# A change to a kernel

A Trainium2 kernel in Tile. Each change is traced through the code before it is run; then its result is given, and at the end why.

## The inputs

From the reference program:

~~~python
D_MODEL = 2048
BATCH = 1
SEQ = 256
DEPTH = 1
CTX_LEN = 256
GRID_W = 64
HEAD_DIM = 64
N_Q_HEADS = D_MODEL // (2 * HEAD_DIM)
N_KV_HEADS = N_Q_HEADS // 4
ATTN_WIDTH = N_Q_HEADS * HEAD_DIM
KV_WIDTH = N_KV_HEADS * HEAD_DIM
POOL_WINDOWS = (2, 4, 8, 16)
POOL_GROUPS = len(POOL_WINDOWS)
POOL_WIDTH = D_MODEL - ATTN_WIDTH
POOL_GROUP_DIM = POOL_WIDTH // POOL_GROUPS
MIX_WIDTH = ATTN_WIDTH + POOL_WIDTH
IN_WIDTH = ATTN_WIDTH + 2 * KV_WIDTH + POOL_WIDTH
D_FF = 4 * D_MODEL
WINDOW = 128
BLOCK = 128
ROPE_BASE = 10000.0
N_MOD = 6
EPS = 1e-6
NEG_INF = -1e30
HEAD_DIM_2 = 128
N_HEADS = 4
BRANCH_WIDTH = N_HEADS * HEAD_DIM_2
N_BRANCHES = 4
DIFF_DIM = HEAD_DIM_2 // 2
IDX_HEADS = 16
IDX_DIM = 64
TOPK_MAX = 256
DILATED_CONFIGS = ((128, 1), (512, 4), (2048, 16))
N_BUCKETS = 32
MAX_DISTANCE = 2048
BLOCK_Q = 128
RMS_EPS = 1e-6
N_BIAS_HEADS = 3 * N_HEADS
QKV_COLS = 3 * BRANCH_WIDTH
IN_OFFSETS = tuple(int(o) for o in np.cumsum(IN_SIZES)[:-1])
def setup_inputs(seed=0):
    out = dict(first_inputs(seed))
    for name, value in second_inputs(seed + 1).items():
        if name != "x":
            out[name + "_2"] = value
    return out
def setup_inputs(seed=0):
    import zlib
    import numpy as np
    out = dict(_drawn_inputs(seed))
    spreads = {}
    factors = {'ctx': 2.785,
     'norm_attn_w': 8.0,
     'norm_mlp_w': 4.705,
     'attn_sink': 8.0,
     'diff_lq1_2': 200.0,
     'diff_lk1_2': 6.645,
     'diff_lq2_2': 45.368,
     'diff_lk2_2': 14.811,
     'diff_subln_w_2': 4.587}
    for name, (base, spread) in spreads.items():
        noise = np.random.default_rng([zlib.crc32(name.encode()), seed]).standard_normal(out[name].shape)
        drawn = base * np.exp(spread * noise) if base else spread * noise
        out[name] = jnp.asarray(drawn.astype(out[name].dtype))
    for name, factor in factors.items():
        out[name] = (out[name] * factor).astype(out[name].dtype)
    return out
~~~

## The kernel

This version passes the check below. Parts that the changes do not touch are left out, as marked.

~~~python
from collections import deque
from contextlib import ExitStack
import concourse.bass as bass
import concourse.tile as tile
from concourse import mybir
from concourse._compat import with_exitstack
FP32 = mybir.dt.float32
F32R = mybir.dt.float32r
AF = mybir.ActivationFunctionType
OP = mybir.AluOpType
AX = mybir.AxisListType
PSUM = bass.MemoryType.PSUM
DRAM = bass.MemoryType.DRAM
D = 2048
T = 256
EPS = 1e-6
NEG = -1e30
LOWEST = -3e38
TAKEN = -3.4e38
RAW, RAW_EXTRA = 3, 2
CTX_AT = "u0"
FILL, ADA_IN, ADA_POOL, ADA_REST = 4, 10, 4, 1
KINDS3 = ("n", "v") * 7 + ("n", "n")
LP1, LAG, LAGK = 1.2, 3, 2
RATES = (1.2, 1.2, 1.2, 1.0)
C1_COS, C1_SIN, C1_SEL, C1_N = 0, 128, 256, 258
C2_TRI, C2_CNT, C2_CAUSAL, C2_SCORE, C2_N = 0, 256, 512, 768, 1024
Z0, GATE0, DSA0, IDXQ0, IDXK0, FOX0, FOXF0, DIFF0, DIL0 = 0, 2048, 10240, 11776, 12800, 12880, 14416, 14420, 15956
@with_exitstack
def two_blocks_kernel(ctx: ExitStack, tc: tile.TileContext, I, out: bass.AP):
    nc = tc.nc
    ctx.enter_context(tc.manual_schedule())
    V, S, G, PE = nc.vector, nc.scalar, nc.gpsimd, nc.tensor
    const = ctx.enter_context(tc.tile_pool(name="const", bufs=1))
    raw_p = ctx.enter_context(tc.tile_pool(name="raw", bufs=RAW))
    w_p = ctx.enter_context(tc.tile_pool(name="w", bufs=5))
    xr = ctx.enter_context(tc.tile_pool(name="xr", bufs=8))
    nat = ctx.enter_context(tc.tile_pool(name="nat", bufs=1))
    dram = ctx.enter_context(tc.tile_pool(name="scratch", bufs=1, space=DRAM))
    ps_p = ctx.enter_context(tc.tile_pool(name="ps", bufs=1, space=PSUM))
    banks = {"acc": 4, "ada": 1, "b": 3}
    def bank(shape, name="bk", tag="b"):
        return ps_p.tile(shape, FP32, tag=tag, name=name, bufs=banks[tag])
    def xtile(tag, dt=F32R, shape=(128, 4, 256)):
        return xr.tile(list(shape), dt, tag=tag, name="x" + tag)
    def act(out_, in_, func=AF.Copy, **kw):
        S.activation(out=out_, in_=in_, func=func, **kw)
    def sub_lo(lo, full, hi):
        V.tensor_tensor(out=lo, in0=full, in1=hi.bitcast(FP32), op=OP.subtract)
    def bc(ap, shape):
        return ap.to_broadcast(shape)
    hp, lp, cq = deque(), deque(), deque()
    ctx_on = [False]
    def step(q):
        while q:
            try:
                next(q[0])
                return True
            except StopIteration:
                q.popleft()
        return False
    lp_rate, due = [1.0], [0.0]
    def beside(w):
        due[0] += w
        while due[0] >= 1:
            due[0] -= 1
            step(lp)
    def tick():
        if not step(hp) and ctx_on[0]:
            step(cq)
        beside(lp_rate[0])
    def drain(q):
        while step(q):
            pass
    items, raws, units = [], {}, []
    state = dict(issued=0, up=0, uw=0, hold=None)
    AHEAD = 3
    extra = dict(pool=None, until=0, raw=0, part=0, main=0, sums=(0, 0))
    from_extra, with_issue = {}, {}
    w_units, wtiles = [], {}
    accs = {}
    after_item, g_part = {}, {}
    def add_w(name, parts, kt, n):
        i = len(items)
        items.append(("w", parts, kt, n))
        for h in range(2):
            units.append((i, h))
            w_units.append((i, h))
        return i
    def add_direct(kind, key, k, src):
        i = len(items)
        items.append((kind, key, k, src))
        units.append((i, 0))
        return i
    def issue():
        i = state["issued"]
        if i >= len(items):
            return
        home = None
        if i < extra["until"]:
            home = "raw" if not extra["raw"] else "part" if not extra["part"] and not (
                extra["sums"][0] <= i <= extra["sums"][1]) else None
        if home:
            extra[home] += 1
            from_extra[i] = home
            r = extra["pool"].tile([128, 2048], FP32, tag=home, name="raw", bufs=1)
        elif extra["main"] < RAW:
            extra["main"] += 1
            r = raw_p.tile([128, 2048], FP32, tag="raw", name="raw")
        else:
            return
        state["issued"] += 1
        it = items[i]
        if i in with_issue:
            with_issue.pop(i)()
        if it[0] == "w":
            _, parts, kt, n = it
            v = r[:, 0:kt * n].rearrange("p (k n) -> p k n", k=kt)
            for src, c0, c1 in parts:
                nc.sync.dma_start(v[:, :, c0:c1], src.rearrange("(k p) n -> p k n", p=128))
            raws[i] = v
        elif it[0] == "ak":
            raws[i] = r[:, 0:4 * it[3].shape[1]].rearrange("p (k n) -> p k n", k=4)
            nc.sync.dma_start(raws[i], it[3].rearrange("(k p) n -> p k n", p=128))
        else:
            raws[i] = r.rearrange("p (k n) -> p k n", k=4)
            nc.sync.dma_start(r, it[3])
    def prep():
        if state["up"] >= len(units):
            return
        i, h = units[state["up"]]
        state["up"] += 1
        it = items[i]
        while i not in raws:
            issue()
        r = raws[i]
        if it[0] == "w":
            _, parts, kt, n = it
            kh = kt // 2
            wh = w_p.tile([128, kh, n], F32R, tag="wh", name="wh")
            wl = w_p.tile([128, kh, n], F32R, tag="wl", name="wl")
            src = r[:, h * kh:(h + 1) * kh, :]
            act(wh, src)
            sub_lo(wl, src, wh)
            wtiles[i, h] = (wh, wl)
            state["uw"] += 1
            done = h == 1
        elif it[0] == "av":
            _, key, k, _ = it
            rf = r.rearrange("p k n -> p (k n)")
            c = cst[:, k, 0:1]
            new = key not in g_part
            if new:
                g_part[key] = extra["pool"].tile([128, 2048], FP32, tag="part", name="g_part", bufs=1)
            gp = g_part[key]
            for h_ in range(2):
                s_ = slice(1024 * h_, 1024 * h_ + 1024)
                if new:
                    V.tensor_scalar(gp[:, s_], rf[:, s_], c, None, op0=OP.mult)
                else:
                    V.scalar_tensor_tensor(out=gp[:, s_], in0=rf[:, s_], scalar=c, in1=gp[:, s_], op0=OP.mult, op1=OP.add)
            done = True
        else:
            kind, key, k, _ = it
            n_k = 4 if kind == "ak" else FILL if key == ("g", 5) else 16
            n = r.shape[2]
            if k == 0:
                accs[key] = bank([128, n], "adab", "ada")
            for j in range(4):
                PE.matmul(out=accs[key][32 * j:32 * j + 32, :], lhsT=cst[:, 4 * k + j if kind == "ak" else k, :],
                          rhs=r[:, j, :], start=k == 0, stop=k == n_k - 1 and key not in g_part)
            if k == n_k - 1:
                if key in g_part:
                    gp = g_part.pop(key)
                    for j in range(4):
                        PE.matmul(out=accs[key][32 * j:32 * j + 32, :], lhsT=ones[:, 0:32], rhs=gp[:, 512 * j:512 * j + 512],
                                  start=False, stop=True)
                rows = b1.tile([128, 512], FP32, tag="rows", name="rows", bufs=1)[:, 0:n]
                act(rows, accs.pop(key))
                after_item[key[0]](rows, *key[1:])
            done = True
        if done:
            raws.pop(i)
            extra[from_extra.get(i, "main")] -= 1
            issue()
    w_used = [0]
    def next_kind():
        return items[units[state["up"]][0]][0] if state["up"] < len(units) else None
    def ahead(n=AHEAD):
        while n and state["uw"] < min(w_used[0] + AHEAD, len(w_units)) and not (
                state["hold"] is not None and state["up"] >= state["hold"] and next_kind() != "w"):
            prep()
            n -= 1
    def take(i, h, n=AHEAD):
        w_used[0] += 1
        while (i, h) not in wtiles:
            prep()
        ahead(n)
        return wtiles.pop((i, h))
    def mm3(acc, xs, wh, wl, first, last):
        hi, lo = xs
        PE.matmul(out=acc, lhsT=hi, rhs=wh, start=first, stop=False)
        PE.matmul(out=acc, lhsT=hi, rhs=wl, start=False, stop=False)
        PE.matmul(out=acc, lhsT=lo, rhs=wh, start=False, stop=last)
    def use_item(i, k0, klast, pairs, ticks=True):
        kt = items[i][2]
        kh = kt // 2
        for h in range(2):
            wh, wl = take(i, h)
            for j in range(kh):
                k = k0 + h * kh + j
                for acc, lhs in pairs:
                    mm3(acc, lhs(k), wh[:, j], wl[:, j], k == 0, k == klast)
            if ticks:
                tick()
    def new_acc(n=512):
        return bank([128, n], "acc", "acc")
    def block(idx, lhs, n=512):
        a = [new_acc(n) for _ in range(2)]
        pairs = [(a[t], (lambda k, t=t: lhs(k, t))) for t in range(2)]
        k = 0
        total = sum(items[i][2] for i in idx)
        for i in idx:
            use_item(i, k, total - 1, pairs)
            k += items[i][2]
        return a
    def pair(order, lhs, before=None):
        acc = [[new_acc() for _ in range(2)] for _ in range(2)]
        n = max(g for _, g, _ in order)
        for e, g, i in order:
            if before:
                before(g)
            use_item(i, 4 * g, 4 * n + 3, [(acc[e][t], (lambda k, t=t: lhs(k, t))) for t in range(2)])
        return acc
    def lhs_of(hi, lo):
        def f(k, t):
            s = slice(t * 128, (t + 1) * 128)
            return hi[k // 4][:, k % 4, s], lo[k // 4][:, k % 4, s]
        return f
    def w_block(w, r0, c0, kts=16, n=512):
        return [add_w("w", [(w[r0 + 512 * g:r0 + 512 * (g + 1), c0:c0 + n], 0, n)], 4, n) for g in range(kts // 4)]
    w_ada, w_in, w_out = I["w_ada"][0], I["w_in"][0], I["w_out"][0]
    w_up, w_down = I["w_mlp_up"][0], I["w_mlp_down"][0]
    w_in2, w_out2 = I["w_in_2"][0], I["w_out_2"][0]
    w_br = I["w_branch_2"][0]
    COLS = {"q0": 0, "q1": 512, "kv": 1024, "u0": 1536, "u1": 2048}
    win_blk = {}
    GROUPS = ((0, 2), (2, 2), (4, 4), (8, 4), (12, 4))
    LAST = len(GROUPS) - 1
    def ada_k(chunk, g, k):
        k0, n = GROUPS[g]
        c = chunk * D + k0 * 128
        add_direct("ak", ("col", chunk, g), k, w_ada[512 * k:512 * (k + 1), c:c + n * 128])
    ada_q, KINDS = deque(), []
    for key, chunk in (("g", 2), ("mod", 4), ("mod", 3)):
        for k in range(16):
            ada_q.append(((key, chunk), k, w_ada[128 * k:128 * (k + 1), chunk * D:(chunk + 1) * D]))
            KINDS.append("a" + KINDS3[k])
    def ada_n(n):
        for _ in range(n):
            if ada_q:
                add_direct(KINDS.pop(0) if KINDS else "an", *ada_q.popleft())
    for k in range(4):
        ada_k(0, 0, k)
    for k in range(4):
        ada_k(1, 0, k)
    IN_ORDER = (("q0", "q1", "u0", "u1", "kv"),) * LAST + (("kv", "u0", "u1", "q0", "q1"),)
    for g, (k0, n) in enumerate(GROUPS):
        nxt = [(c, g + 1, k) for c in range(2) for k in range(4)] if g < LAST else []
        for nm in IN_ORDER[g]:
            win_blk[nm, g] = add_w("w", [(w_in[128 * k0:128 * (k0 + n), COLS[nm]:COLS[nm] + 512], 0, 512)], n, 512)
            for _ in range(2):
                if nxt:
                    ada_k(*nxt.pop(0))
                elif g == LAST and len(ada_q) > 48 - ADA_IN:
                    ada_n(1)
    wo_blk = {}
    def add_wo(n, g):
        wo_blk[n, g] = add_w("w", [(w_out[512 * g:512 * (g + 1), 512 * n:512 * n + 512], 0, 512)], 4, 512)
    for n in range(4):
        for g in (2, 3):
            add_wo(n, g)
            ada_n(ADA_POOL)
    for n in (0, 2):
        for g in (0, 1):
            for e in (0, 1):
                add_wo(n + e, g)
                ada_n(ADA_REST)
    assert not ada_q
    up_blk, down_blk, fill_unit = {}, {}, []
    for k in range(16):
        ada_q.append((("g", 5), k, w_ada[128 * k:128 * (k + 1), 5 * D:6 * D]))
    sums = [i for i, it in enumerate(items) if it[0] == "av"]
    extra["sums"] = (sums[0], sums[-1] + 12)
    KINDS.extend(["an"] * FILL + ["av"] * (16 - FILL))
    def wtile(w, r, c):
        return add_w("w", [(w[r:r + 512, c:c + 512], 0, 512)], 4, 512)
    LATE = tuple((e, g) for gs in ((0, 1, 2), (3,)) for e in (0, 1) for g in gs)
    BOTH = tuple((e, g) for g in range(4) for e in (0, 1))
    count = [0]
    for c in range(4):
        for n in range(4):
            up_blk[c, n] = []
            for e, g in BOTH if c + n == 0 else [] if c == 0 and n == 1 else [(0, g) for g in range(4)]:
                up_blk[c, n].append((e, g, wtile(w_up, 512 * g, c * 2048 + (n + e) * 512)))
                if c:
                    count[0] += 1
                    ada_n(count[0] % 2)
                elif n + g + e == 0:
                    fill_unit.append(len(units))
                    ada_n(FILL)
        for n in range(4):
            down_blk[c, n] = [wtile(w_down, c * 2048 + 512 * g, n * 512) for g in range(4)]
    assert not ada_q
    def pair_w(w, r0, c0, c1, order):
        return [(e, g, wtile(w, r0 + 512 * g, (c0, c1)[e])) for e, g in order]
    in2 = {}
    for nm, c0, nb in (("dsa", DSA0, 3), ("sm", 0, 0), ("idx", IDXQ0, 2), ("fox", FOX0, 3), ("diff", DIFF0, 3),
                       ("dil", DIL0, 3), ("z", Z0, 4)):
        if nm == "sm":
            in2["sm"] = [add_w("w", [(w_in2[:, IDXK0:IDXK0 + 80], 0, 80), (w_in2[:, FOXF0:FOXF0 + 4], 80, 84)], 16, 84)]
        else:
            if nm == "dsa":
                in2["dsa", 0] = pair_w(w_in2, 0, c0, c0 + 512, LATE)
            for j in range(2 if nm == "dsa" else 0, nb):
                in2[nm, j] = w_block(w_in2, 0, c0 + 512 * j)
    br_blk = {}
    for n in range(4):
        for b in range(4):
            in2["gate", b, n] = w_block(w_in2, 0, GATE0 + b * D + n * 512)
            br_blk[b, n] = [add_w("w", [(w_br[b, :, n * 512:(n + 1) * 512], 0, 512)], 4, 512)]
    wo2_blk = [pair_w(w_out2, 0, 0, 512, LATE), *(w_block(w_out2, 0, 512 * n) for n in (2, 3))]
    ident = const.tile([128, 128], FP32, name="ident")
    nc.sync.dma_start(ident, I["ident"])
    b1_stack = ctx.enter_context(ExitStack())
    b1 = b1_stack.enter_context(tc.tile_pool(name="b1", bufs=2, reuse_waits="tile"))
    def rows_of(dst, r0, nm, n):
        a = I[nm]
        S.dma_start(dst[r0:r0 + n, :], bass.AP(tensor=a.tensor, offset=a.offset, ap=[[128, n], [1, 128]]))
    crows = b1.tile([32, 128], FP32, name="crows", bufs=1)
    rows_of(crows, 0, "c", 16)
    rows_of(crows, 16, "c_ctx", 16)
    extra.update(pool=b1, until=up_blk[1, 0][0][2])
    for _ in range(2):
        issue()
    xn = nat.tile([128, 2, D], FP32, tag="n1", name="xn")
    cn = nat.tile([128, 2, D], FP32, tag="n2", name="cn")
    def load_x(t):
        def f():
            nc.sync.dma_start(xn[:, t], I["x"][0, t * 128:(t + 1) * 128, :])
        return f
    def load_ctx(t):
        def f():
            nc.sync.dma_start(cn[:, t], I["ctx"][0, t * 128:(t + 1) * 128, :])
        return f
    c1 = b1.tile([128, C1_N], FP32, name="c1", bufs=1)
    vrows = b1.tile([72, 128], FP32, name="vrows", bufs=1)
    brows = b1.tile([96, 128], FP32, name="brows", bufs=1)
    rows_of(brows, 0, "b_ada", 96)
    S.dma_start(c1, I["c1"])
    for r0, nm, n in ((0, "norm_attn_w", 16), (16, "norm_mlp_w", 16), (32, "final_norm_w", 16), (48, "norm_w_2", 16),
                      (64, "pool_scale", 8)):
        rows_of(vrows, r0, nm, n)
    with_issue[2] = load_x(0)
    with_issue[3] = load_x(1)
    with_issue[win_blk["q1", 0]] = load_ctx(0)
    with_issue[win_blk["u0", 0]] = load_ctx(1)
    for _ in range(RAW + RAW_EXTRA - 2):
        issue()
    sink = b1.tile([128, 8, 2, 2], FP32, name="sink", bufs=1)
    a = I["attn_sink"]
    sink1 = b1.tile([128, 16], FP32, name="sink1", bufs=1)
    G.dma_start(sink1, bass.AP(tensor=a.tensor, offset=a.offset, ap=[[0, 128], [1, 16]]))
    gb = {}
    def gate_bias(chunk):
        gb[chunk] = b1.tile([128, 512], FP32, tag="gb", name="gb", bufs=1)
        G.memset(gb[chunk], 0.0)
        a = I["b_ada"]
        for n in range(4):
            G.dma_start(gb[chunk][32 * n:32 * n + 1, :], bass.AP(tensor=a.tensor, offset=a.offset + chunk * D + n * 512,
                                                                 ap=[[512, 1], [1, 512]]))
    ones = const.tile([128, 128], FP32, name="ones")
    G.memset(ones, 1.0)
    half_neg = const.tile([128, 8], FP32, name="half_neg")
    G.memset(half_neg, -0.5)
    warm = b1.tile([128, 1], FP32, name="warm", bufs=1)
    act(warm, half_neg[:, 0:1], AF.Sigmoid)
    bk = bank([128, 32])
    PE.transpose(bk, crows, ident[0:32, 0:32])
    sg = b1.tile([128, 32], FP32, name="sg", bufs=1)
    act(sg, bk, AF.Sigmoid)
    cst = b1.tile([128, 16, 32], FP32, name="cst", bufs=1)
    G.memset(cst, 0.0)
    V.tensor_tensor(out=cst[:, :, 0:2].rearrange("p k c -> p c k"), in0=bk.rearrange("p (c k) -> p c k", c=2),
                    in1=sg.rearrange("p (c k) -> p c k", c=2), op=OP.mult)
    vt = const.tile([128, 72], FP32, name="vt")
    bt = const.tile([128, 96], FP32, name="bt")
    naw, nmw, fnw, nw2, psc = (vt[:, a:b] for a, b in ((0, 16), (16, 32), (32, 48), (48, 64), (64, 72)))
    fnw2c = const.tile([128, 16], FP32, name="fnw2c")
    def vectors():
        bk = bank([128, 4, 128])
        PE.transpose(bk[:, 0, 0:72], vrows, ident[0:72, 0:72])
        PE.transpose(bk[:, 1, 0:96], brows, ident[0:96, 0:96])
        V.tensor_copy(out=vt, in_=bk[:, 0, 0:72])
        V.tensor_copy(out=bt, in_=bk[:, 1, 0:96])
        V.tensor_tensor(out=fnw2c, in0=fnw, in1=nw2, op=OP.mult)
    gate_bias(2)
    identr = b1.tile([128, 128], F32R, name="identr", bufs=1)
    V.tensor_copy(out=identr, in_=ident)
    maskr = b1.tile([128, 2, 128], F32R, name="maskr", bufs=1)
    mask = b1.tile([128, 2, 128], FP32, tag="p", name="mask", bufs=3)
    G.dma_start(mask, I["mask"])
    V.tensor_copy(out=maskr, in_=mask)
    sink8 = b1.tile([128, 8, 2, 2], FP32, name="sink8", bufs=1)
    V.tensor_copy(out=sink, in_=bc(sink1.rearrange("p (a e) -> p a e", e=2)[:, :, None, :], [128, 8, 2, 2]))
    V.tensor_scalar(sink8, sink, 8.0, None, op0=OP.mult)
    def rstd_of(ss, n, name, width=D):
        r = const.tile([128, n], FP32, tag="rstd", name=name, bufs=6)
        V.tensor_scalar(r, ss, 1.0 / width, EPS, op0=OP.mult, op1=OP.add)
        G.tensor_tensor(out=r, in0=r, in1=half_neg[:, 0:n], op=OP.pow)
        return r
    def squares(x2d, ss_col, pool, j=None):
        if j is None:
            j = pool.tile([128, 512], FP32, tag="rm", name="junk")
        act(j, x2d, AF.Square, accum_out=ss_col)
    ss0 = const.tile([128, 4, 4], FP32, name="ss0")
    sum0 = const.tile([128, 4], FP32, name="sum0")
    def first_norm(src, t, i):
        for q in range(4):
            squares(src[:, t, q * 512:(q + 1) * 512], ss0[:, i, q:q + 1], b1)
        V.tensor_reduce(out=sum0[:, i:i + 1], in_=ss0[:, i], axis=AX.X, op=OP.add)
        r = rstd_of(sum0[:, i:i + 1], 1, "rs0")
        V.tensor_scalar(src[:, t], src[:, t], r, None, op0=OP.mult)
    for t in range(2):
        first_norm(xn, t, t)
    def ctx_norm():
        for t in range(2):
            first_norm(cn, t, 2 + t)
            yield
    sh_col = const.tile([128, 16, 2], FP32, name="sh_col")
    sc_col = const.tile([128, 16, 2], FP32, name="sc_col")
    shm_col = const.tile([128, 16], FP32, name="shm_col")
    scm_col = const.tile([128, 16], FP32, name="scm_col")
    hx, hc = [], []
    def scaled(src, hi, lo, sc):
        act(hi, src, scale=sc)
        V.scalar_tensor_tensor(out=lo, in0=src, scalar=sc, in1=hi.bitcast(FP32), op0=OP.mult, op1=OP.subtract)
    def affine(src, hi, lo, pr, k0, sc, sh):
        v = b1.tile([128, 2, 256], FP32, tag="v", name="v")
        for j in range(2):
            k = k0 + 2 * pr + j
            act(v[:, j], src[:, j], AF.Identity, scale=sc[:, k:k + 1], bias=sh[:, k:k + 1])
        act(hi[:, 2 * pr:2 * pr + 2], v)
        sub_lo(lo[:, 2 * pr:2 * pr + 2], v, hi[:, 2 * pr:2 * pr + 2])
    cq.append(ctx_norm())
    def first_cols(rows, chunk, g):
        if chunk == 0:
            colbs[g] = bank([128, 2, 4, 2], "colb")
        hp.append(first_cols_post(rows, chunk, g, colbs[g]))
        if chunk == 1:
            hp.append(h_group(g, 0))
            cq.append(h_group(g, 1))
    def first_cols_post(rows, chunk, g, colb):
        k0, n = GROUPS[g]
        for m in range(n):
            PE.matmul(out=colb[:, chunk, m, :], lhsT=rows[:, m * 128:(m + 1) * 128], rhs=c1[:, C1_SEL:C1_SEL + 2],
                      start=True, stop=True)
        s = slice(k0, k0 + n)
        b = bc(bt[:, 16 * chunk + k0:16 * chunk + k0 + n, None], [128, n, 2])
        if chunk == 0:
            V.tensor_tensor(out=sh_col[:, s], in0=colb[:, 0, 0:n], in1=b, op=OP.add)
        else:
# ... lines 473 to 475 left out
        yield
    def mod_cols(rows, chunk):
        bk = bank([128, 4, 4], "colr")
        for m in range(4):
            PE.matmul(out=bk[:, m, :], lhsT=rows[:, m * 128:(m + 1) * 128], rhs=ident[:, 0:128:32], start=True, stop=True)
        dst = shm_col if chunk == 3 else scm_col
        V.tensor_tensor(out=dst.rearrange("p (j m) -> p m j", j=4), in0=bk,
                        in1=bt[:, 16 * chunk:16 * chunk + 16].rearrange("p (j m) -> p m j", j=4), op=OP.add)
        if chunk == 4:
            V.scalar_tensor_tensor(out=dst, in0=dst, scalar=1.0, in1=nmw, op0=OP.add, op1=OP.mult)
        yield
    g_rows, colbs = {}, {}
    after_item["col"] = first_cols
    after_item["mod"] = lambda rows, chunk: hp.append(mod_cols(rows, chunk))
    def g_done(rows, chunk):
        g_rows[chunk] = rows
        if chunk == 2:
            V.tensor_tensor(out=gb[2], in0=rows, in1=gb[2], op=OP.add)
            g_rows[2] = gb[2]
# ... lines 495 to 509 left out
    def emit_until(i):
        while units[state["up"]][0] < i:
            prep()
    def in_block(nm, g, more=False):
# ... lines 514 to 517 left out
        for h in range(2):
            wh, wl = take(i, h)
            for iw, w in enumerate(who):
                while len(w) < k0 + n:
                    assert step((hp, cq)[iw])
                if h == 0:
                    a += [new_acc() for _ in range(2)]
# ... lines 525 to 547 left out
    while len(hx) < 2:
        step(hp)
    for g in range(LAST):
        for nm in IN_ORDER[g]:
# ... lines 552 to 556 left out
    def rope(ps, nh, t, tag):
        m = b1.tile([128, 512], FP32, tag="rm", name="rm")[:, 0:nh * 64]
# ... lines 559 to 567 left out
        for a in range(nh // 4):
            r = b1.tile([128, 4, 2, 64], FP32, tag=tag, name="dup", bufs=3 if tag == "p" else 2)
# ... lines 570 to 573 left out
    x1 = nat.tile([128, 2, D], FP32, tag="n1", name="x1")
    for t in range(2):
        G.dma_start(x1[:, t], I["x"][0, t * 128:(t + 1) * 128, :])
    KH, KL = [], []
    QS = []
    def dup_t(dst, src):
        PE.transpose(dst, src.rearrange("p b d -> p (b d)"), ident)
    def k_post(j):
# ... lines 582 to 584 left out
        else:
            kr = b1.tile([128, 4, 2, 64], FP32, tag="p", name="dup", bufs=3)
# ... lines 587 to 617 left out
    def pool(a):
# ... lines 619 to 625 left out
        for g in range(2):
# ... lines 627 to 631 left out
            pt = b1.tile([128, 2, 256], FP32, tag="p", name="pt", bufs=3)
# ... lines 633 to 640 left out
                              rhs=pts[g][:, c, :], start=c == 0, stop=c == 1)
            for d in range(2):
                k = 2 * g + d
                scaled(bk[:, d], mx_hi[2 + a][:, k], mx_lo[2 + a][:, k], psc[:, 4 * a + k:4 * a + k + 1])
            if a + g == 2:
                done["pool"] = 1
            yield
    in_block("kv", LAST)
    for _ in range(2):
        KH.append(xtile("R", shape=(128, 2, 512)))
        KL.append(xtile("R", shape=(128, 2, 512)))
    for j in (2, 0, 3, 1):
        hp.append(k_post(j))
    vn = [proj[nm][:, t, 256:512] for nm in ("kv", "kvc") for t in range(2)]
    for a in range(2):
        in_block(f"u{a}", LAST, True)
        hp.append(pool(a))
    in_block("q0", LAST, True)
    QS.append(nat.tile([128, 16, 256], F32R, tag="n2", name="QS"))
    for t in range(2):
        hp.append(q_post(0, t))
    in_block("q1", LAST, True)
    while "pool" not in done:
        step(hp)
    lp.extend(hp)
    hp.clear()
    for t in range(2):
        lp.append(q_post(1, t))
    negm = b1.tile([128, 32], FP32, name="negm", bufs=1)
    psum_ = b1.tile([128, 32], FP32, name="psum_", bufs=1)
    esk = b1.tile([128, 32], FP32, name="esk", bufs=1)
    rcp = b1.tile([128, 32], FP32, name="rcp", bufs=1)
    sinkf, sink8f = (e.rearrange("p a t e -> p (a t e)") for e in (sink, sink8))
    def attn1():
        sb, pb, ob, fin = {}, {}, {}, []
        for u in range(32 + 5):
            if u < 32:
                h, t = 2 * (u // 4) + u % 2, u // 2 % 2
                g = h // 4
                s = bank([128, 512], "s", "acc")
                q = QS[0][:, h, t * 128:(t + 1) * 128]
                PE.matmul(out=s, lhsT=q, rhs=KH[g // 2][:, g % 2, :], start=True, stop=False)
                m = 1 - t
                PE.matmul(out=s[:, m * 128:(m + 1) * 128], lhsT=identr, rhs=maskr[:, t], start=False, stop=False)
                PE.matmul(out=s, lhsT=q, rhs=KL[g // 2][:, g % 2, :], start=False, stop=True)
                mx = b1.tile([128, 1], FP32, tag="mx", name="mx")
                V.tensor_reduce(out=mx, in_=s, axis=AX.X, op=OP.max)
                V.tensor_scalar(negm[:, u:u + 1], mx, sink8f[:, u:u + 1], -0.125, op0=OP.max, op1=OP.mult)
                p = b1.tile([128, 512], FP32, tag="p", name="p", bufs=3)
                act(p, s, AF.Exp, scale=0.125, bias=negm[:, u:u + 1], accum_out=psum_[:, u:u + 1])
                sb[u] = p
                done["scores"] = u == 31
                yield
            w = u - 3
            if 0 <= w < 32 and w % 2 == 1:
                pair_, t = w // 4, w // 2 % 2
                g = pair_ // 2
                if t == 0:
                    ob[pair_] = bank([128, 2, 2, 128], "o")
                for j in range(4):
                    for e in range(2):
                        PE.matmul(out=ob[pair_][64 * e:64 * e + 64, 0, t, :], lhsT=vn[j][:, g * 64:(g + 1) * 64],
                                  rhs=pb[w - 1 + e][:, j, :], start=j == 0, stop=j == 3)
                del pb[w - 1], pb[w]
                if t == 1:
                    c = slice(w - 3, w + 1)
                    V.tensor_tensor(out=esk[:, c], in0=sinkf[:, c], in1=negm[:, c], op=OP.add)
                    act(esk[:, c], esk[:, c], AF.Exp)
                    V.tensor_tensor(out=rcp[:, c], in0=esk[:, c], in1=psum_[:, c], op=OP.add)
                    V.reciprocal(out=rcp[:, c], in_=rcp[:, c])
                    rw = b1.tile([128, 2, 2, 64], FP32, tag="v", name="rw")
                    V.tensor_copy(out=rw, in_=bc(rcp[:, c].rearrange("p (t e) -> p t e", t=2)[:, :, :, None], [128, 2, 2, 64]))
                    o = b1.tile([128, 2, 128], FP32, tag="v", name="o")
                    act(o, ob[pair_][:, 0])
                    fin.append((pair_, rw, o, u))
                yield
            if 0 <= u - 2 < 32:
                p = sb.pop(u - 2)
                bk = bank([128, 4, 128])
                for j in range(4):
                    PE.transpose(bk[:, j, :], p[:, j * 128:(j + 1) * 128], ident)
                pt = b1.tile([128, 4, 128], FP32, tag="pt", name="pt")
                act(pt, bk)
                pb[u - 2] = pt
                yield
            if fin and fin[0][3] < u:
                pair_, rw, o, _ = fin.pop()
                bk = ob.pop(pair_)
                for t in range(2):
                    PE.transpose(bk[:, 1, t, :], rw[:, t].rearrange("p e d -> p (e d)"), ident)
                V.tensor_tensor(out=o, in0=o, in1=bk[:, 1], op=OP.mult)
                if pair_ % 4 == 0:
                    mx_hi[pair_ // 4], mx_lo[pair_ // 4] = xtile("X"), xtile("X")
                hi, lo = (e[pair_ // 4][:, pair_ % 4] for e in (mx_hi, mx_lo))
                o = o.rearrange("p t n -> p (t n)")
                act(hi, o)
                sub_lo(lo, o, hi)
                yield
    def g_row(chunk, n):
        bk = bank([128, 512], "grow")
        PE.matmul(out=bk, lhsT=bc(ident[:, 32 * n:32 * n + 1], [128, 128]), rhs=g_rows[chunk], start=True, stop=chunk == 2)
        if chunk == 5:
            PE.matmul(out=bk, lhsT=ones, rhs=g_part["g", 5][:, n * 512:(n + 1) * 512], start=False, stop=True)
        g = b1.tile([128, 512], FP32, tag="rm", name="g")
        act(g, bk)
        return g
    fm = lhs_of(mx_hi, mx_lo)
    ss1 = const.tile([128, 2, 4], FP32, name="ss1")
    def add_gated(a, n, square):
        g = g_row(2, n)
        for t in range(2):
            o = b1.tile([128, 512], FP32, tag="rm", name="o")
            xs = x1[:, t, n * 512:(n + 1) * 512]
            V.tensor_tensor(out=o, in0=a[t], in1=g, op=OP.mult)
            V.tensor_tensor(out=xs, in0=xs, in1=o, op=OP.add)
            if square:
                squares(xs, ss1[:, t, n:n + 1], b1)
    def ada_next():
        kind = next_kind()
        if kind in ("an", "av"):
            prep()
            if kind == "an":
                beside(LP1 * 1.4)
            return True
    lp.append(attn1())
    state["hold"] = 0
    for n in range(4):
        a = [new_acc() for _ in range(2)]
        for g in (2, 3):
            i = wo_blk[n, g]
            for h in range(2):
                wh, wl = take(i, h, 0)
                for j in range(2):
                    k = 4 * g + 2 * h + j
                    ahead(1)
                    for t in range(2):
                        mm3(a[t], fm(k, t), wh[:, j], wl[:, j], k == 8, k == 15)
                        beside(LP1)
                    ada_next()
            while ada_next():
                pass
            ahead()
        add_gated(a, n, False)
        del a
    while not done["scores"]:
        step(lp)
    state["hold"] = fill_unit[0]
    xTs = []
    def x1_t(n):
        xt = xtile("R", FP32)
        xTs.append(xt)
        yield
        for pr in range(2):
            bk = bank([128, 2, 256])
            for j in range(2):
                for t in range(2):
                    c = n * 512 + (2 * pr + j) * 128
                    PE.transpose(bk[:, j, t * 128:(t + 1) * 128], x1[:, t, c:c + 128], ident)
            for j in range(2):
                k = 4 * n + 2 * pr + j
                act(xt[:, 2 * pr + j], bk[:, j], scale=scm_col[:, k:k + 1])
            yield
    for n in (0, 2):
        acc = [[new_acc() for _ in range(2)] for _ in range(2)]
        for g in (0, 1):
            if g:
                drain(lp)
            for e in range(2):
                use_item(wo_blk[n + e, g], 4 * g, 7, [(acc[e][t], (lambda k, t=t: fm(k, t))) for t in range(2)])
                if g:
                    add_gated(acc[e], n + e, True)
                    hp.append(x1_t(n + e))
    sum1 = const.tile([128, 2], FP32, name="sum1")
    V.tensor_reduce(out=sum1, in_=ss1, axis=AX.X, op=OP.add)
    rs1 = rstd_of(sum1, 2, "rs1")
    while next_kind() in ("an", "av"):
        prep()
    state["hold"] = None
    drain(hp)
    gate_bias(5)
    hm_hi, hm_lo = [], []
    rsb = bank([128, 256], "rsb")
    for t in range(2):
        dg = b1.tile([128, 128], FP32, tag="v", name="dg")
        V.tensor_scalar(dg, ident, rs1[:, t:t + 1], None, op0=OP.mult)
        PE.matmul(out=rsb[:, t * 128:(t + 1) * 128], lhsT=ones, rhs=dg, start=True, stop=True)
    def hm_group(n):
        hi, lo = xtile("X"), xtile("X")
        for pr in range(2):
            y = xTs[n][:, 2 * pr:2 * pr + 2]
            V.tensor_tensor(out=y, in0=y, in1=bc(rsb[:, None, :], [128, 2, 256]), op=OP.mult)
            for j in range(2):
                k = 4 * n + 2 * pr + j
                h = hi[:, 2 * pr + j]
                act(h, y[:, j], AF.Identity, bias=shm_col[:, k:k + 1])
                V.scalar_tensor_tensor(out=lo[:, 2 * pr + j], in0=y[:, j], scalar=shm_col[:, k:k + 1],
                                       in1=h.bitcast(FP32), op0=OP.add, op1=OP.subtract)
            if pr:
                hm_hi.append(hi)
                hm_lo.append(lo)
            yield
            if n > 1:
                yield
    def have_hm(g):
        while len(hm_hi) <= g:
            assert step(hp)
    for n in range(4):
        hp.append(hm_group(n))
    macc = nat.tile([128, 2, D], FP32, tag="n2", name="macc")
    ss2 = const.tile([128, 2, 4], FP32, name="ss2")
    x2_hi, x2_lo = [], []
    def up_post(rs, hi, lo):
        for pr in range(2):
            bk = bank([128, 2, 256])
            for j in range(2):
                for t in range(2):
                    PE.transpose(bk[:, j, t * 128:(t + 1) * 128], rs[t][:, (2 * pr + j) * 128:(2 * pr + j + 1) * 128], ident)
            v = b1.tile([128, 2, 256], FP32, tag="v", name="v")
            act(v, bk, AF.Square)
            V.tensor_copy(out=hi[:, 2 * pr:2 * pr + 2], in_=v)
            sub_lo(lo[:, 2 * pr:2 * pr + 2], v, hi[:, 2 * pr:2 * pr + 2])
            yield
    def x2_group(n):
        hi, lo = xtile("X"), xtile("X")
        yield
        for pr in range(2):
            bk = bank([128, 2, 256])
            for j in range(2):
                k = 4 * n + 2 * pr + j
                for t in range(2):
                    PE.transpose(bk[:, j, t * 128:(t + 1) * 128], x1[:, t, k * 128:(k + 1) * 128], ident)
            for j in range(2):
                scaled(bk[:, j], hi[:, 2 * pr + j], lo[:, 2 * pr + j], fnw2c[:, 4 * n + 2 * pr + j:4 * n + 2 * pr + j + 1])
            if pr:
                x2_hi.append(hi)
                x2_lo.append(lo)
            yield
    fh = lhs_of(hm_hi, hm_lo)
    for c in range(4):
        if c == 1:
            V.tensor_tensor(out=gb[5], in0=g_rows[5], in1=gb[5], op=OP.add)
            g_rows[5] = gb[5]
        h_hi, h_lo = [], []
        for n in range(4):
# ... lines 885 to 888 left out
            for t in range(2):
                r = b1.tile([128, 512], FP32, tag="p", name="r", bufs=3)
# ... lines 891 to 916 left out
    r12 = const.tile([128, 2], FP32, name="r12")
# ... lines 918 to 920 left out
    b2 = b2_stack.enter_context(tc.tile_pool(name="b2", bufs=2, reuse_waits="tile"))
    def wt(shape, name="w"):
        return b2.tile(list(shape), FP32, tag="w", name=name, bufs=6)
    def row_piece(r, vec, q):
        G.dma_start(r, bass.AP(tensor=vec.tensor, offset=vec.offset + q * 512, ap=[[0, 128], [1, 512]]))
        return r
    sum2 = const.tile([128, 2], FP32, name="sum2")
# ... lines 928 to 946 left out
    c2 = b2.tile([128, C2_N], FP32, name="c2", bufs=1)
# ... lines 948 to 950 left out
    relb = b2.tile([32, 12], FP32, name="relb", bufs=1)
    G.dma_start(relb, I["rel_bias_2"])
    hv = b2.tile([128, 2, 512], FP32, tag="T", name="hv")
# ... lines 954 to 956 left out
    sw8 = b2.tile([128, 128], FP32, name="sw8", bufs=1)
    a = I["diff_subln_w_2"]
    G.dma_start(sw8, bass.AP(tensor=a.tensor, offset=a.offset, ap=[[0, 128], [1, 128]]))
    lqk = b2.tile([128, 4, 64], FP32, name="lqk", bufs=1)
# ... lines 961 to 963 left out
    fb = b2.tile([128, 4], FP32, name="fb", bufs=1)
    a = I["fox_b_f_2"]
    G.dma_start(fb, bass.AP(tensor=a.tensor, offset=a.offset, ap=[[0, 128], [1, 4]]))
    dist_bias = dram.tile([12, 128, 383], FP32, name="dist_bias")
    lam = b2.tile([128, 4], FP32, name="lam", bufs=1)
    def tables():
# ... lines 970 to 976 left out
        for i in range(2):
            pr = b2.tile([128, 64], FP32, tag="lp", name="lp", bufs=1)
# ... lines 979 to 985 left out
    def bias_tile(h0):
        t = b2.tile([128, 4, 256], FP32, tag="T", name="T")
        G.dma_start(t, bass.AP(tensor=dist_bias.tensor, offset=dist_bias.offset + h0 * 128 * 383 + 127,
                               ap=[[382, 128], [128 * 383, 4], [1, 256]]))
        return t
    f2 = lhs_of(x2_hi, x2_lo)
    QT, KT, VN, done = {}, {}, {}, {}
    def ensure(*names):
        for nm in names:
            while nm not in done:
                assert step(lp), nm
    def qk_post(nats, dst):
        yield
# ... lines 999 to 1009 left out
    def proj_t(idx, a=None, names=()):
        a = a or block(idx, f2)
        ensure(*names)
        drain_r12()
        nats = []
        for t in range(2):
            n_ = b2.tile([128, 512], FP32, tag="n", name="n", bufs=4)
            act(n_, a[t], scale=r12[:, t:t + 1])
            nats.append(n_)
        dst = xtile("R", FP32)
        hp.append(qk_post(nats, dst))
        return dst
    ready = []
    def drain_r12():
        if not ready:
            drain(hp)
            ready.append(1)
    def proj_v(idx, *names):
        a = block(idx, f2)
        ensure(*names)
        dst = xtile("R", FP32, (128, 2, 512))
        for t in range(2):
            act(dst[:, t], a[t], scale=r12[:, t:t + 1])
        return dst
    def have_x2(g):
        while len(x2_hi) <= g:
            assert step(hp)
    def qkv(nm, names=((), ())):
        a = pair(in2[nm, 0], f2, have_x2) if nm == "dsa" else (None, None)
        QT[nm] = proj_t(in2[nm, 0], a[0], names[0])
        KT[nm] = proj_t(in2.get((nm, 1)), a[1], names[0])
        VN[nm] = proj_v(in2[nm, 2], *names[1])
    onat = None
    UNITS = ((0, (0, 1, 2, 3), 128), (1, (0, 1), 256), (1, (2, 3), 256))
    def raw_scores(nm, u, part=None):
        t, hs, nk = UNITS[u]
        p = slice(0, 128) if part is None else slice(64 * part, 64 * part + 64)
        s = bank([128, len(hs), nk], "s")
        for i, h in enumerate(hs):
            PE.matmul(out=s[:, i, :], lhsT=QT[nm][p, h, t * 128:(t + 1) * 128], rhs=KT[nm][p, h, 0:nk],
                      start=True, stop=True)
        return s
    def biased(s, u, scale, bias):
        t, hs, nk = UNITS[u]
        L = wt([128, len(hs), nk], "L")
        b = bias[t] if isinstance(bias, tuple) else bias
        b = b[:, hs[0]:hs[-1] + 1, b.shape[2] - nk:]
        V.scalar_tensor_tensor(out=L, in0=s, scalar=scale, in1=b, op0=OP.mult, op1=OP.add)
        return L
    def tops(L, nh):
        st = b2.tile([128, 3, 4], FP32, tag="st", name="st", bufs=8)
        V.tensor_reduce(out=st[:, 0, 0:nh], in_=L, axis=AX.X, op=OP.max)
        V.tensor_scalar(st[:, 1, 0:nh], st[:, 0, 0:nh], -1.0, None, op0=OP.mult)
        return L, st
    def exps(u, x):
        L, st = x
        for i in range(len(UNITS[u][1])):
            act(L[:, i], L[:, i], AF.Exp, bias=st[:, 1, i:i + 1], accum_out=st[:, 2, i:i + 1])
        return x
    def turn(e, u):
        t, hs, nk = UNITS[u]
        bk = bank([128, 4, 128])
        ef = e.rearrange("p h k -> p (h k)")
        for j in range(4):
            PE.transpose(bk[:, j, :], ef[:, j * 128:(j + 1) * 128], ident)
        pt = b2.tile([128, 4, 128], FP32, tag="pt", name="pt")
        if u % 2:
            V.tensor_copy(out=pt, in_=bk)
        else:
            act(pt, bk)
        return pt
    def times_v(nm, pt, u):
        t, hs, nk = UNITS[u]
        nj = nk // 128
        o = bank([128, len(hs), 128], "o")
        for i, h in enumerate(hs):
            for j in range(nj):
                PE.matmul(out=o[:, i, :], lhsT=pt[:, i * nj + j, :], rhs=VN[nm][:, j, h * 128:(h + 1) * 128],
                          start=j == 0, stop=j == nj - 1)
        return o
    def out_view(b, u):
        t, hs, nk = UNITS[u]
        return onat[:, b, t, hs[0] * 128:(hs[-1] + 1) * 128].rearrange("p (h d) -> p h d", h=len(hs))
    def pipelined(stages, n=3):
        live = {}
        for i in range(n + len(stages) - 1):
            for k, f in enumerate(stages):
                if 0 <= i - k < n:
                    live[i - k] = f(i - k, live.get(i - k))
                    yield
    def store(b):
        def f(u, x):
            nm, pt, r = x
            nh = len(UNITS[u][1])
            o = times_v(nm, pt, u)
            V.tensor_tensor(out=out_view(b, u), in0=o, in1=bc(r[:, 0:nh, None], [128, nh, 128]), op=OP.mult)
        return f
    def turned(nm):
        def f(u, x):
            e, st = x
            nh = len(UNITS[u][1])
            V.reciprocal(out=st[:, 0, 0:nh], in_=st[:, 2, 0:nh])
            return nm, turn(e, u), st[:, 0]
        return f
    SC = 128.0 ** -0.5
    def dsa(qi, ki, w4):
# ... lines 1116 to 1118 left out
        for t in range(2):
            nk = 128 * (t + 1)
            sc = b2.tile([128, 256], FP32, tag="sc", name="sc")
# ... lines 1122 to 1139 left out
            for rnd in range(8):
                m8 = b2.tile([128, 8], FP32, tag="m8", name="m8")
# ... lines 1142 to 1149 left out
        def first(u, _):
            t, hs, nk = UNITS[u]
            L = biased(raw_scores("dsa", u), u, SC, bias)
            V.tensor_tensor(out=L, in0=L, in1=bc(keep[t][:, None, 0:nk], [128, len(hs), nk]), op=OP.add)
            return tops(L, len(hs))
        yield from pipelined((first, exps, turned("dsa"), store(0)))
        done["dsa"] = 1
    def fox(f_nat):
        drain(hp)
        f = b2.tile([128, 5, 8], FP32, name="f", bufs=1)
# ... lines 1160 to 1181 left out
        cq = b2.tile([128, 2, 4], FP32, name="cq", bufs=1)
# ... lines 1183 to 1187 left out
        a0 = b2.tile([128, 4, 128], FP32, name="a0", bufs=1)
        a1 = b2.tile([128, 4, 256], FP32, tag="T", name="a1")
# ... lines 1190 to 1203 left out
        def first(u, _):
            return tops(biased(raw_scores("fox", u), u, SC, (a0, a1)), len(UNITS[u][1]))
        yield from pipelined((first, exps, turned("fox"), store(1)))
        done["fox"] = 1
    def diff():
        drain(hp)
        bias = bias_tile(4)
        def part(i):
            return lambda u: tops(biased(raw_scores("diff", u, i), u, 0.125, bias), len(UNITS[u][1]))
        def first(u, _):
            return part(0)(u)
        def second(u, x):
            exps(u, x)
            return x, part(1)(u)
        def third(u, x):
            exps(u, x[1])
            return x
        def fourth(u, x):
            nh = len(UNITS[u][1])
            (L0, s0), (L1, s1) = x
            V.reciprocal(out=s0[:, 0, 0:nh], in_=s0[:, 2, 0:nh])
            V.reciprocal(out=s1[:, 0, 0:nh], in_=s1[:, 2, 0:nh])
            V.tensor_scalar(s1[:, 0, 0:nh], s1[:, 0, 0:nh], lam[:, 3:4], None, op0=OP.mult)
            for i in range(nh):
                V.tensor_scalar(L1[:, i], L1[:, i], s1[:, 0, i:i + 1], None, op0=OP.mult)
                V.scalar_tensor_tensor(out=L0[:, i], in0=L0[:, i], scalar=s0[:, 0, i:i + 1], in1=L1[:, i],
                                       op0=OP.mult, op1=OP.subtract)
            return L0
        def fifth(u, e):
            return turn(e, u)
        def sixth(u, pt):
            nh = len(UNITS[u][1])
            ps = times_v("diff", pt, u)
            st = b2.tile([128, 3, 4], FP32, tag="st", name="st", bufs=8)
            j = wt([128, 512], "junk")
            for i in range(nh):
                act(j[:, 0:128], ps[:, i], AF.Square, scale=2.0 ** -70, accum_out=st[:, 1, i:i + 1])
            return ps, st
        def seventh(u, x):
            nh = len(UNITS[u][1])
            ps, st = x
            V.tensor_scalar(st[:, 2, 0:nh], st[:, 1, 0:nh], 2.0 ** -12, None, op0=OP.is_lt)
            o = wt([128, nh, 128], "o")
            V.tensor_tensor(out=o, in0=ps, in1=bc(st[:, 2, 0:nh, None], [128, nh, 128]), op=OP.mult)
            return o, st
        def eighth(u, x):
            nh = len(UNITS[u][1])
            o, st = x
            j = wt([128, 512], "junk")
            for i in range(nh):
                act(j[:, 0:128], o[:, i], AF.Square, accum_out=st[:, 0, i:i + 1])
            return x
        def last(u, x):
            nh = len(UNITS[u][1])
            o, st = x
            rs = rstd_of(st[:, 0, 0:nh], nh, "rsd", 128)
            ov = out_view(2, u)
            for i in range(nh):
                V.scalar_tensor_tensor(out=ov[:, i], in0=o[:, i], scalar=rs[:, i:i + 1], in1=sw8, op0=OP.mult, op1=OP.mult)
# ... lines 1263 to 1267 left out
        def first(u, _):
            return tops(biased(raw_scores("dil", u), u, SC, bias), len(UNITS[u][1]))
        def third(u, x):
            t, hs, nk = UNITS[u]
            nh = len(hs)
            L, st = x
            V.tensor_tensor(out=L, in0=L, in1=bc(c2[:, None, C2_CNT + 256 - nk:C2_CNT + 256], [128, nh, nk]), op=OP.mult)
            V.tensor_reduce(out=st[:, 2, 0:nh], in_=L, axis=AX.X, op=OP.add)
            return x
# ... lines 1277 to 1279 left out
    sm = b2.tile([128, 2, 4], FP32, name="sm", bufs=1)
    w4 = b2.tile([128, 2, 16], FP32, name="w4", bufs=1)
    ki = b2.tile([128, 256], FP32, name="ki", bufs=1)
# ... lines 1283 to 1313 left out
    onat = nat.tile([128, 4, 2, 512], FP32, tag="n2", name="onat")
# ... lines 1315 to 1326 left out
    def split_t(src_of, hi, lo, pr):
        bk = bank([128, 2, 256])
        for j in range(2):
            for t in range(2):
                PE.transpose(bk[:, j, t * 128:(t + 1) * 128], src_of(2 * pr + j, t), ident)
        act(hi[:, 2 * pr:2 * pr + 2], bk)
        sub_lo(lo[:, 2 * pr:2 * pr + 2], bk, hi[:, 2 * pr:2 * pr + 2])
    def t_post(src, hi, lo):
        yield
        for pr in range(2):
            split_t(lambda k, t: src[t][:, k * 128:(k + 1) * 128], hi, lo, pr)
            yield
    for b, nm in enumerate(("dsa", "fox", "diff", "dil")):
# ... lines 1340 to 1342 left out
        for t in range(2):
            sg_ = wt([128, 512], "sg")
            act(sg_, a[t], AF.Sigmoid, scale=r12[:, t:t + 1])
            y = b2.tile([128, 512], FP32, tag="n", name="y", bufs=4)
# ... lines 1347 to 1354 left out
    merged = nat.tile([128, 2, D], FP32, tag="n2", name="merged")
# ... lines 1356 to 1360 left out
    b3 = ctx.enter_context(tc.tile_pool(name="b3", bufs=2, reuse_waits="tile"))
    fy = [lhs_of([y_hi[b]], [y_lo[b]]) for b in range(4)]
    m_hi, m_lo = [], []
    for n in range(4):
        for b in range(4):
            gs = [merged[:, t, 0:512] for t in range(2)] if n + b == 0 else []
            a = block(in2["gate", b, n], f2) if n + b else ()
            for t in range(len(a)):
                g = b3.tile([128, 512], FP32, tag="g", name="g", bufs=4)
# ... lines 1370 to 1379 left out
        if n < 3:
            hi, lo = (b3.tile([128, 4, 256], F32R, tag="M", name="M", bufs=6) for _ in range(2))
# ... lines 1382 to 1387 left out
    for q in range(4):
        w_row.append(row_piece(b3.tile([128, 512], FP32, tag="row", name="row", bufs=4), I["final_norm_w_2"], q))
    fo = lhs_of(m_hi, m_lo)
    def finish(a, n, t):
        xs = x2[:, t, n * 512:(n + 1) * 512]
        V.tensor_tensor(out=xs, in0=a[t], in1=xs, op=OP.add)
        squares(xs, ss2[:, t, n:n + 1], b3)
        if n < 3:
            V.tensor_tensor(out=xs, in0=xs, in1=w_row[n], op=OP.mult)
    def leave(t):
        V.tensor_reduce(out=sum2[:, t:t + 1], in_=ss2[:, t], axis=AX.X, op=OP.add)
        r = rstd_of(sum2[:, t:t + 1], 1, "rs4")
        xs = x2[:, t, 3 * 512:]
        V.tensor_tensor(out=xs, in0=xs, in1=w_row[3], op=OP.mult)
        for q in range(4):
            s = slice(q * 512, (q + 1) * 512)
            if q % 2:
                act(x2[:, t, s], x2[:, t, s], scale=r)
            else:
                V.tensor_scalar(x2[:, t, s], x2[:, t, s], r, None, op0=OP.mult)
            nc.sync.dma_start(out[0, t * 128:(t + 1) * 128, s], x2[:, t, s])
# ... lines 1409 to 1426 left out
_INS = ["x", "c", "ctx", "c_ctx", "norm_attn_w", "norm_mlp_w", "w_ada", "b_ada", "w_in", "attn_sink", "pool_w",
# ... lines 1428 to 1430 left out
_OUTS = [((1, 256, 2048), "float32")]
# ... lines 1432 to 1471 left out
def kernel(**inputs):
# ... lines 1473 to 1479 left out
    for name, a in [(n, inputs[n]) for n in _INS] + list(_constants().items()):
        a = _np.ascontiguousarray(a)
        arrays[f"in_{name}_dram"] = a
        args[name] = nc.dram_tensor(f"in_{name}_dram", a.shape, _mybir.dt.from_np(a.dtype), kind="ExternalInput").ap()
    outs = []
    for i, (shape, dtype) in enumerate(_OUTS):
        dt = _mybir.dt.from_np(_np.dtype(dtype))
        outs.append(nc.dram_tensor(f"out_{i}_dram", shape, dt, kind="ExternalOutput").ap())
# ... lines 1488 to 1493 left out
~~~

## The check

Each version is built for the chip and then run in the instruction-level simulator with its race detector on. The run must end, and the outputs must be finite and agree with the reference within bounds. A version can fail by a data race, a semaphore race, a deadlock, NaN or inf, wrong values, a read of memory that it has not written, or a refusal by the build. The simulator fills memory that was never written with NaN and refuses most reads of bytes that still belong to an earlier tile. Tile gives a tile its slot at its first write; tiles of one tag take their slots in the order in which the code first writes them, while other ready work may be reordered; a deadlock over slots is found when the kernel is built.

## Change 1, to the kernel above

~~~diff
--- before.py
+++ after.py
@@ -19,8 +19,9 @@
 TAKEN = -3.4e38
 RAW, RAW_EXTRA = 3, 2
 CTX_AT = "u0"
-FILL, ADA_IN, ADA_POOL, ADA_REST = 4, 10, 4, 1
+FILL, ADA_IN = 4, 10
 KINDS3 = ("n", "v") * 7 + ("n", "n")
+ADA_POOL = (5, 5, 5, 5, 5, 5, 4, 4)
 LP1, LAG, LAGK = 1.2, 3, 2
 RATES = (1.2, 1.2, 1.2, 1.0)
 C1_COS, C1_SIN, C1_SEL, C1_N = 0, 128, 256, 258
@@ -255,7 +256,7 @@
     for key, chunk in (("g", 2), ("mod", 4), ("mod", 3)):
         for k in range(16):
             ada_q.append(((key, chunk), k, w_ada[128 * k:128 * (k + 1), chunk * D:(chunk + 1) * D]))
-            KINDS.append("a" + KINDS3[k])
+            KINDS.append("an" if chunk == 2 else "a" + KINDS3[k])
     def ada_n(n):
         for _ in range(n):
             if ada_q:
@@ -280,12 +281,11 @@
     for n in range(4):
         for g in (2, 3):
             add_wo(n, g)
-            ada_n(ADA_POOL)
+            ada_n(ADA_POOL[2 * n + g - 2])
     for n in (0, 2):
         for g in (0, 1):
             for e in (0, 1):
                 add_wo(n + e, g)
-                ada_n(ADA_REST)
     assert not ada_q
     up_blk, down_blk, fill_unit = {}, {}, []
     for k in range(16):
~~~

### Trace

1. The diff, hunk by hunk.
   - Constants: `ADA_REST` goes, and `ADA_POOL` becomes an 8-tuple summing to 38.
   - KINDS: the 16 chunk-2 items all become "an". This touches the `ada` PSUM bank (bufs 1), tag `part` (bufs 1) and `extra["sums"]`.
   - Pool-phase loop: 5,5,5,5,5,5,4,4 ada items after the eight `add_wo` calls.
   - Rest loop: no ada items any more. Tag `rows` (bufs 1), written at each k == 15, is affected by where those items now fall.

2. Item counts. `ada_q` holds 48. The last in-group has five names with two slots each, and `len(ada_q) > 48 - ADA_IN` admits ada 0..9. The eight pool slots then start at ada 10, 15, 20, 25, 30, 35, 40, 44 and end at 47. 10 + 38 = 48, so `assert not ada_q` holds. `KINDS.pop(0)` stays aligned, since KINDS also has 48 entries when consumed. The tuple index `2 * n + g - 2` runs 0..7.

3. Does chunk 2 still sum correctly? Key ("g",2): k == 0 makes the bank, k = 1..15 accumulate, and `stop=k == n_k - 1 and key not in g_part` is true at k = 15, n_k being 16. No `g_part` exists, so the ones-matmul is skipped. All sixteen slices are added once; values are kept.

4. Is the gate ready for `add_gated(a, 0, False)`? Chunk 2 k = 15 is ada 15, first in slot 1, after wo(0,3). `while ada_next(): pass` after g = 3 preps it before `add_gated`, and `g_done` reads its rows at once. Closed.

5. Tag `part`: the first "av" is now mod 4 k = 1 (ada 17). `prep` consumes units in order, so a raw tile in `part` with a lower index is finished before `g_part` is made. The last "av" is ada 45; ada 46 and 47 follow directly, and `g_part` is popped at 47, two items later. `sums[-1] + 12` bars `part` for longer than the at most five outstanding raws reach. Mod 4's `g_part` is popped at ada 31, before ada 33 makes mod 3's. No fault.

6. Tag `rows`: who reads each tile, and when is that read emitted? At k == 15: `rows = b1.tile(..., tag="rows", bufs=1)`, `act(rows, accs.pop(key))`, then for "mod" `hp.append(mod_cols(rows, chunk))`. The append emits nothing; the reading matmuls `lhsT=rows[:, m * 128:...]` come only when `hp` is stepped.
   - Mod 4 k = 15 is ada 31, in slot 4 (30..34), after wo(2,2). `mod_cols(rows, 4)` enters `hp`.
   - Mod 3 k = 15 is ada 47, in slot 7 (44..47), after wo(3,3).

7. Is `hp` stepped between them? The pool loop calls `take(i, h, 0)`, `ahead(1)`, `mm3`, `beside(LP1)`, `ada_next()`. `beside` does `step(lp)`; `ada_next` does `prep` and `beside`. `tick`, which steps `hp`, is reached only through `use_item`, absent here. The printed `attn1` never steps `hp`, nor does `add_gated`. The earlier `lp.extend(hp); hp.clear()` ran before ada 31. The first later `hp` step is the tick inside `use_item(wo_blk[0, 0], ...)`. The bodies of `q_post` and `k_post` are left out, but they are post-processing generators already queued in `lp`.

8. Before the change, ada 42..47 followed the rest-phase `add_wo` calls, so ticks emitted `mod_cols` of chunk 4 before ada 47. Now n = 3, g = 3 ends with `while ada_next(): pass`, which emits ada 47's `act(rows, ...)` while chunk 4's rows are still unread.

9. Following it on the engines. The new `rows` takes its only slot at its first write, a ScalarE activation. That write needs the old tile released, hence the four `mod_cols(.., 4)` matmuls on TensorE. Those are emitted after the first half of `use_item(wo_blk[0, 0])`, whose matmuls read `wh`. Its `act(wh, src)` is emitted by `prep` after unit 47, because units are ordered and `ahead` stops at non-"w" under `hold` 0. So `act(wh)` stands behind `act(rows)` on ScalarE. The Trainium skill's PSUM page gives the ScalarE queue as strict FIFO, and its TensorE page has matmuls start in program order. The ring is: rows write → mod_cols matmul → wo(0,0) matmul → wh activation → rows write. The kernel also uses `manual_schedule`, so nothing suggests it is rearranged.

10. The remaining places: `ada` bank reuse is in order because `accs.pop` is read before the next k == 0. `while next_kind() in ("an", "av")` before the MLP finds nothing, harmlessly. `hold = fill_unit[0]` refers to later units and is unaffected.

11. Weighing: sums, counts and `part` are sound. The unread single-slot `rows` tile of chunk 4 meets the next writer of its tag before its reader is issued. That holds for every input, and slot waiting turns it into a cycle the build should find. The forecast is a deadlock.

Verdict before the run: it deadlocks (chance of passing: 5 in 100).

### Result

The version deadlocked.

~~~text
DeadlockException: Deadlock detected!
Tile rows_3104 (needed by I-3105, InstActivation from kernel.py::48) is waiting for a slot of tag 'rows' (without tag= or offset=, a tile's tag is its name) of pool 'b1' (bufs=1); all of that tag's slots are held by rows_2464.
Tile raw_3132 (needed by I-3133, InstDMACopy from kernel.py::121) is waiting for a slot of tag 'raw' (without tag= or offset=, a tile's tag is its name) of pool 'b1' (bufs=1); all of that tag's slots are held by raw_2979.
If the tiles on a line above must be live at the same time, raise bufs= for their tag or give some of them another tag.
  line 1488, in kernel: with _tile.TileContext(nc) as tc:
~~~

## Trying a fix

Steps 6 to 9 found it: `rows_3104` is chunk 3's tile, and `rows_2464`, holding the only `rows` slot in `b1`, is chunk 4's, still unread. `raw_3132` waiting on `raw_2979` likely follows from the stalled ScalarE queue. The pool loop must emit the queued `mod_cols` readers.

~~~diff
--- before.py
+++ after.py
@@ -780,4 +780,5 @@
             while ada_next():
                 pass
+            drain(hp)
             ahead()
         add_gated(a, n, False)
~~~

Draining `hp` after each pool slot emits chunk 4's `mod_cols` behind ada 31, long before ada 47 writes `rows`; chunk 3's follows its own slot. No tile is added. The new risk is one `colr` bank among the three of tag `b` beside `attn1`, which by its printed lines holds only `o` across yields. `hp` was cleared before this loop, so little else can move. A fault hidden behind the first remains possible. Chance of passing: 88 in 100.

The patched version passed the check.

The run confirms that draining `hp` in the pool loop cures the build's deadlock; the patched version was not run on a chip. All 38 ada items stay in the pool phase. The `mod_cols` of both chunks lose their places among the `use_item` ticks. The code shows another place: `after_item["mod"]` could emit the reader at once. The message names no chunk, so chunks 3 and 4 are inferred from the code.

## Why change 1 failed

A tile waits while all slots of its tag are held, as the message states; the emission order comes from the code. Before the change, 10 + 8 × 4 = 42 ada items preceded the rest phase. Ada 47 stood behind the sixth wo tile of that phase, so `use_item` ticks emitted chunk 4's reader before it.

On a chip. The build stops while the instructions are being ordered, so no program exists and nothing reaches a chip.

The trace in hindsight. The forecast was right, by the right cause. Steps 6 to 9 decided it. Step 10 is false where it says that the loop "before the MLP finds nothing". In fact `ahead` stops at `fill_unit[0]` with both halves of the first up tile prepared, so `next_kind()` is "an" and the loop preps the `FILL` = 4 chunk-5 items.

Steps 4 and 8 also name the wrong call. `ada_next()` runs four times inside the two halves of each wo tile. Those calls prep ada 15 and ada 47, in their own slots at the latest, before the `while ada_next(): pass` after g = 3 is reached. Neither conclusion changes: ada 15 is prepped before the first `add_gated`, and ada 47 before chunk 4's reader is stepped.

Step 7's "reached only through `use_item`" holds for the printed lines; it rested partly on left-out bodies. Its remark that `k_post` was already queued in `lp` is false: `hp` runs its generators in order, so those of `k_post` had ended before `pool` set `done["pool"]`, and `lp.extend(hp)` comes after that. Step 9's view that nothing is rearranged under `manual_schedule` was a guess. The result settles that the `rows` wait cannot be met; it does not name the ring's matmuls. The patched version changes only when `hp` is stepped, and its pass bears out that the unread tile was the fault.

To carry over. When work items move between phases, check for each tag whose slots can all be held that the queued generator which last reads one of the tiles holding them is stepped before the write that needs a slot, or that this reader waits for nothing queued behind that write. Check also which queues each phase's loop actually steps.
